# A change to a kernel

A Trainium2 kernel in raw Bass. Each change is traced through the code before it is run; then its result is given, and at the end why.

## The inputs

From the reference program:

~~~python
D_MODEL = 1024
BATCH = 1
SEQ = 512
DEPTH = 2
PLE_DIM = 256
MLA_HEADS = 8
MLA_NOPE = 64
MLA_ROPE = 32
MLA_V = 64
MLA_QK = MLA_NOPE + MLA_ROPE
MLA_Q_LORA = 384
MLA_KV_LORA = 128
ROPE_THETA = 10000.0
Q_BLOCK = 128
FNET_GROUPS = 4
GQA_Q_HEADS = 8
GQA_KV_HEADS = 2
GQA_GROUP = GQA_Q_HEADS // GQA_KV_HEADS
GQA_HEAD_DIM = 64
WINDOW = 128
WIN_BLOCK = 128
FFN_DIM = -(-8 * D_MODEL // (3 * 256)) * 256
RMS_EPS = 1e-6
IN_SPLITS = (MLA_Q_LORA, MLA_KV_LORA, MLA_ROPE,
             GQA_Q_HEADS * GQA_HEAD_DIM, GQA_KV_HEADS * GQA_HEAD_DIM, GQA_KV_HEADS * GQA_HEAD_DIM,
             D_MODEL, D_MODEL, D_MODEL)
IN_COLS = sum(IN_SPLITS)
HEAD_DIM = 64
A_HEADS = 8
B_HEADS = 4
DILATED_CONFIGS = ((128, 1), (512, 4), (2048, 16))
MAX_WINDOW = 2048
A_WIDTH = A_HEADS * HEAD_DIM
B_QK_WIDTH = B_HEADS * 2 * HEAD_DIM
B_V_WIDTH = B_HEADS * 2 * HEAD_DIM
ATTN_IN = 3 * A_WIDTH + 2 * B_QK_WIDTH + B_V_WIDTH
ATTN_OUT = A_WIDTH + B_V_WIDTH
LRU_WIDTH = D_MODEL
def setup_inputs(seed=0):
    out = dict(first_inputs(seed))
    for name, value in second_inputs(seed + 1).items():
        if name != "x":
            out[name + "_2"] = value
    return out
def setup_inputs(seed=0):
    import zlib
    import numpy as np
    out = dict(_drawn_inputs(seed))
    spreads = {}
    factors = {'mla_q_norm': 4.023,
     'gqa_sink': 5.316,
     'attn_norm_2': 6.695,
     'a_q_norm_2': 8.0,
     'a_k_norm_2': 8.0,
     'b_q_norm_2': 8.0,
     'b_k_norm_2': 8.0,
     'b_sub_norm_2': 8.0,
     'b_lam_q1_2': 7.848,
     'b_lam_k1_2': 8.0,
     'rec_norm_2': 8.0,
     'rec_conv_b_2': 5.307,
     'rec_gate_a_b_2': 58.297,
     'rec_gate_x_b_2': 56.971,
     'ffn_norm_2': 5.825,
     'ffn_conv_b_2': 8.0}
    for name, (base, spread) in spreads.items():
        noise = np.random.default_rng([zlib.crc32(name.encode()), seed]).standard_normal(out[name].shape)
        drawn = base * np.exp(spread * noise) if base else spread * noise
        out[name] = __import__('jax').numpy.asarray(drawn.astype(out[name].dtype))
    for name, factor in factors.items():
        out[name] = (out[name] * factor).astype(out[name].dtype)
    return out
~~~

## The kernel

This version passes the check below. Parts that the changes do not touch are left out, as marked.

~~~python
from contextlib import ExitStack
import numpy as np
import concourse.bass as bass
from concourse import mybir
P = 128
SEQ = 512
ST = SEQ // P
DM = 1024
DT = DM // P
LAYERS = 2
FFN1 = 2816
FT1 = FFN1 // P
FFN2 = 3 * DM
FT2 = FFN2 // P
MLA_H, MLA_QK, MLA_NOPE, MLA_ROPE, MLA_V = 8, 96, 64, 32, 64
Q_LORA, KV_LORA = 384, 128
QT = Q_LORA // P
HD = 64
# ... lines 19 to 27 left out
FGROUP = 256
FGROUPS = DM // FGROUP
UH = SEQ // 2 + 2
# ... lines 31 to 52 left out
    at, n = {}, 0
# ... lines 54 to 63 left out
    for name, tiles in names:
        at[name] = n
# ... lines 66 to 123 left out
class Stage:
# ... lines 125 to 127 left out
        self.kind, self.reps, self.units, self.tiles, self.per = kind, reps, units, tiles, per
        self.u0, self.t0, self.base = u0, t0, base
# ... lines 130 to 132 left out
        self.first, self.last, self.op, self.mode, self.heads, self.comps = first, last, op, mode, heads, comps
        self.out, self.l, self.proj, self.rope, self.qk, self.att = out, l, proj, rope, qk, att
        self.norm, self.taps = norm, taps
    def at(self, signal, k, r=0):
        return self.base.get(signal, 0) + r * self.per.get(signal, 0) + k
    def unit(self, j, r=0):
        return self.u0 + r * self.units + j
    def bank(self, k):
        return (self.t0 + k) % BANKS
    def use(self, k, r=0):
        return (self.t0 + k) // BANKS + r * (self.tiles // BANKS)
def plan():
    steps, count = [], {}
    at = [0, 0]
    def add(kind, reps=1, units=0, tiles=0, per=(), **opt):
        st = Stage(kind, reps, units, tiles, dict(per), u0=at[0], t0=at[1], base=dict(count), **opt)
        at[0] += reps * units
        at[1] += reps * tiles
        for k, v in st.per.items():
            count[k] = count.get(k, 0) + reps * v
        steps.append(st)
        return st
    def norm(rb, width, where="now"):
        return add("norm", per={k: 1 for k in ("norm_summed", "mean_square_ready", "factors_ready", "factors_spread", "factor_rows_ready")}, rb=rb, width=width, where=where)
    def operand(src, dst, gain, n, stat, y=None, gy=None, t=0, made=None):
        per = {"operand_hi_ready": n, "operand_ready": n}
# ... lines 159 to 162 left out
        return add("operand", per=per, src=src, dst=dst, gain=gain, n=n, stat=stat, y=y, gy=gy, t=t, made=made)
    def need(kt):
        return count["operand_ready"] - kt
    def branch(kt, src, first, last, op=None, norms=()):
        op, per = need(kt) if op is None else op, {"gate_ready": 2} | ({} if first else {"product_ready": 2})
        if last:
            per |= {"operand_hi_ready": 2, "operand_ready": 2}
        return add("branch", 4, 4, 4, per, kt=kt, src=src, first=first, last=last, op=op, norm=norms)
# ... lines 171 to 176 left out
        per = {}
# ... lines 178 to 181 left out
    def attention(mode, heads, comps, out, **opt):
        n = heads * comps * ST
        per = {k: n for k in ("scores_ready", "neg_max_ready", "exp_ready", "inverse_ready", "probs_ready", "probs_turned", "turned_copied")}
        per |= {"item_multiplied": n}
        per |= {"gqa": {"sink_exp_ready": n, "sink_added": n}, "mla": {"max_ready": n}, "dilated": {"bias_scaled": heads}, "diff": {"lambda_applied": n}}[mode]
# ... lines 187 to 190 left out
        return add("attention", tiles=heads, per=per, mode=mode, heads=heads, comps=comps, out=out, **opt)
    add("init", tiles=DT, per={"rows_turned": DT, "dft_hi_ready": 1, "dft_lo_ready": 1})
    for l in range(LAYERS):
        operand("X", "H", f"norm_mix_pre{l}", DT, True, **(dict(made=steps[0]) if l == 0 else {}), **(dict(y="YP", gy=f"norm_ple{l - 1}") if l else {}))
        op = need(DT)
        n = norm("X", DM, "inner")
        f = add("fourier", tiles=2 * ST + 2 * FGROUPS + 1, per={"channels_transformed": 8, "tokens_transformed": 9, "operand_hi_ready": 8, "dft_loaded": 32, "nyquist_cleared": 2, "nyquist_loaded": 16}, op=op, norm=n, l=l)
        if l == 0:
            add("tables1", per={"table_stepped": 16, "table_looked_up": 8})
        add("fourier_branch", units=2 * DT, tiles=3 * DT, per={"weights_folded": 2 * DT, "gate_ready": DT, "unfolded": DT, "product_ready": DT}, made=f)
        pr = add("proj", units=11, tiles=12, per={"keys_cleared": 1, "keys_copied": 4, "values_turned": 1})
        attention("gqa", GQA_H, 1, "OC", l=l, proj=pr)
        need_oc = need(GQA_H // 2)
        operand("CQ", "CQ", f"mla_q_norm{l}", QT, True, made=pr)
        nq = norm("Q", Q_LORA, "inner")
        operand("CQ", "CQ", f"mla_kv_norm{l}", 1, True, t=QT, made=pr)
        nk = norm("K", KV_LORA, "inner")
        need_cq = need(QT + 1)
        branch(GQA_H // 2, "OC", False, False, need_oc, (nq, nk))
        heads = add("mla_heads", units=5, tiles=20, per={"part_multiplied": 4 + 11}, op=need_cq)
        rp = add("rope", tiles=MLA_H + 1, per={"rope_rotated": 9, "cos_applied": 9, "rope_added": 9, "rope_keys_spread": 1}, proj=pr, heads=heads)
        attention("mla", MLA_H, 1, "OA", l=l, rope=rp)
        branch(MLA_H // 2, "OA", False, True)
        out_y("MG", DT, "YH")
        norm("Y", DM)
        operand("X", "H", f"norm_ffn_pre{l}", DT, True, y="YH", gy=f"norm_mix_post{l}")
        op = need(DT)
        n = norm("X", DM, "inner")
        add("swiglu", FT1 // 2, 4, 4, {"gate_ready": 2, "product_ready": 2, "operand_hi_ready": 2, "operand_ready": 2}, op=op, norm=n)
        out_y("F1", FT1, "YH")
        norm("Y", DM)
        add("ple_in", tiles=2, per={"ple_loaded": 16, "ple_turned": 2, "operand_hi_ready": 2, "operand_ready": 2}, l=l)
        operand("X", "H", None, DT, False, y="YH", gy=f"norm_ffn_post{l}")
        add("zero", per={"sum_cleared": 1})
        add("ple", 4, 4, 4, {"product_ready": 2, "square_ready": 2, "square_added": 2}, op=need(DT + 2))
        norm("Y", DM)
    operand("X", "H", "attn_norm_20", DT, True, y="YP", gy=f"norm_ple{LAYERS - 1}")
    op = need(DT)
    n = norm("X", DM, "inner")
# ... lines 230 to 236 stand in the diff
    residual("O2", DT, "ffn_norm_20")
    def conv_ffn(l, gain):
        op = need(DT)
        n = norm("X", DM, "inner")
        add("zero_u", per={"zeros_set": 1}, taps=3)
        add("conv_ffn", FT2 // 2, 4, 4, {"conv_begun": 4, "conv_tap_added": 8, "gate_ready": 2, "product_ready": 2, "operand_hi_ready": 2, "operand_ready": 2}, l=l, op=op, norm=n)
        residual("F2", FT2, gain)
    conv_ffn(0, "rec_norm_20")
    op = need(DT)
    n = norm("X", DM, "inner")
    add("zero_u", per={"zeros_set": 1}, taps=4)
    add("rec_conv", 2, 4, 4, {"conv_begun": 4, "conv_tap_added": 12, "operand_hi_ready": 4, "operand_ready": 4}, op=op, norm=n)
    add("rec_lru", units=2 + DT, tiles=3 * DT, per={"part_multiplied": 14, "gate_ready": DT, "decay_abs_ready": 1, "decay_exp_ready": 1, "decay_stepped": LP_STEPS, "decay_ready": 8, "tanh_ready": 8, "decay_squared": 8, "decay_rest_ready": 8,
# ... lines 250 to 252 left out
    add("out", tiles=8, per={"rows_turned": 8, "output_stored": 16 * ST})
    return steps
STEPS = plan()
def build(nc, wall, wnyq, xin, pin, posi, posc, cols, consts, gmask, dft, dftc, dil, lamv, out_):
    with ExitStack() as ctx:
# ... lines 258 to 268 left out
        X = place("X", [P, DT, SEQ])
# ... lines 270 to 272 left out
        HQ = place("HQ", [P, 16, SEQ], at=h_at)
# ... lines 274 to 285 left out
        RC = {k: place(f"RC{k}", [P, 16]) for k in "XYQK"}
        MX, NM, SM, RS, ES = (place(n, [P, 4]) for n in ("MX", "NM", "SM", "RS", "ES"))
# ... lines 288 to 302 left out
        def work(name, shape, at, dt=F32):
            return place(name, shape, dt, at=s_at + int(at * KB))
        XROWS = work("XROWS", [P, ST, DM], 0)
        POSI, POSC_I = work("POSI", [P, SEQ], 64, I32), work("POSC_I", [P, ST], 66, I32)
        POSF, POSC = work("POSF", [P, SEQ], 68), work("POSC", [P, ST], 70)
        ANG, TURN = work("ANG", [P, SEQ], 72), work("TURN", [P, SEQ], 74)
        GM, TDRAW = work("GM", [P, 3 * P], 76), work("TDRAW", [P, 2, FGROUP], 32)
        DFT, PG = work("DFT", [P, 2, ST, UH], 0), work("PG", [P, ST, FGROUPS, FGROUP], 9)
        OBH, OBL = work("OBH", [P, DT, UH], 25, F32R), work("OBL", [P, DT, UH], 33.5, F32R)
        WF, WN, NY = work("WF", [P, FOLDED, 2 * FGROUPS * P], 42), work("WN", [P, DM], 50), work("NY", [P, UH], 54)
        MG = work("MG", [P, DT, SEQ], 80)
        CQ, QC, K2 = work("CQ", [P, 4, SEQ], 0), work("QC", [P, 4, SEQ], 30), work("K2", [P, 4, SEQ], 38)
        VCT, VR, KRAW = work("VCT", [P, SEQ], 58), work("VR", [P, ST, P], 60), work("KRAW", [P, SEQ], 12)
        RBQ, RBK = work("RBQ", [P, SEQ], 8), work("RBK", [P, SEQ], 10)
        PT, BT = work("PT", [P, TURNED, SEQ], 14), work("BT", [P, 2, ST, 3 * P], 46)
        CQH, CQL = work("CQH", [P, 4, SEQ], 14, F32R), work("CQL", [P, 4, SEQ], 22, F32R)
        QA, KA, VA = work("QA", [P, MLA_H, SEQ], 30), work("KA", [P, MLA_H, SEQ], 46), work("VA", [P, ST, SEQ], 0)
        OCH, OCL = work("OCH", [P, 4, SEQ], 62, F32R), work("OCL", [P, 4, SEQ], 70, F32R)
        OAH, OAL = work("OAH", [P, 4, SEQ], 62, F32R), work("OAL", [P, 4, SEQ], 70, F32R)
        MGH, MGL = work("MGH", [P, DT, SEQ], 14, F32R), work("MGL", [P, DT, SEQ], 30, F32R)
        F1H, F1L = work("F1H", [P, FT1, SEQ], 0, F32R), work("F1L", [P, FT1, SEQ], 44, F32R)
        POH, POL, PROWS = work("POH", [P, 2, SEQ], 0, F32R), work("POL", [P, 2, SEQ], 4, F32R), work("PROWS", [P, ST, PLE], 8)
        YP = work("YP", [P, DT, SEQ], 16)
        QKV, PT2 = work("QKV", [P, ST, 3 * DM], 0), work("PT2", [P, TURNED, SEQ], 48)
# ... lines 327 to 332 stand in the diff
        RT, IT = work("RT", [P, DT, SEQ], 64), work("IT", [P, DT, SEQ], 80)
        DECAY = work("DECAY", [P, DT, SEQ], 32)
        ROH, ROL = work("ROH", [P, DT, SEQ], 16, F32R), work("ROL", [P, DT, SEQ], 48, F32R)
        YROWS = work("YROWS", [P, ST, DM], 0)
        pair = {"H": (HH, HL), "OB": (OBH, OBL), "OC": (OCH, OCL), "OA": (OAH, OAL), "MG": (MGH, MGL), "CQ": (CQH, CQL),
                "F1": (F1H, F1L), "O2": (O2H, O2L), "F2": (F2H, F2L), "RO": (ROH, ROL)}
        source = {"X": X, "CQ": CQ, "YH": YH, "YP": YP}
        RB = {"X": RBX, "Y": RBY, "Q": RBQ, "K": RBK}
        ps = [ctx.enter_context(nc.psum_tensor(f"ps{b}", [P, SEQ], F32)) for b in range(8)]
        score_ps, turn_ps, stat_ps = ps[4:6], ps[6:8], ps[7]
        raw = [sem(f"raw{s}") for s in range(SLOTS)]
        wt_hi, wt_lo = sem("wt_hi"), sem("wt_lo")
        unit_used = sem("unit_used")
        bank_free = [sem(f"bank_free{b}") for b in range(BANKS)]
# ... lines 347 to 350 left out
        S = {}
# ... lines 352 to 355 left out
        for st in STEPS:
            for name in st.per:
                sig(name)
        def repeat(e, st, body, peel=0):
# ... lines 360 to 378 left out
        def half(h, n=HD):
            return slice((h % 2) * n, (h % 2) * n + n)
# ... lines 381 to 385 left out
        def _(sp):
# ... lines 387 to 390 left out
            with sp.Fori(0, left) as i:
                for s in range(SLOTS):
                    sp.wait_ge(unit_used, i * SLOTS + s + 1)
                    sp.dma_start(WRAW[:, s, :], wall[bass.ds((i + 1) * SLOTS + s, 1)].rearrange("o p n -> (o p) n"))\
                      .then_inc(raw[s], 16)
            for u in range(SLOTS + left * SLOTS, NU):
                sp.wait_ge(unit_used, u - SLOTS + 1)
                sp.dma_start(WRAW[:, u % SLOTS, :], wall[u]).then_inc(raw[u % SLOTS], 16)
        @block.tensor
        def _(pe):
# ... lines 401 to 406 left out
            def tile(st, j, k, r, src, kt, k0=0, ready=None, start=True, stop=True):
# ... lines 408 to 417 left out
                mm.then_inc(unit_used, 1)
            def norm(st):
# ... lines 420 to 429 left out
            def init(st):
# ... lines 431 to 439 left out
            def fourier(st):
# ... lines 441 to 475 left out
            def fourier_branch(st):
                f = st.made
                for n in range(DT):
# ... lines 479 to 496 left out
                    mm.then_inc(unit_used, 1)
            def branch(st):
                def body(r):
                    for j in range(4):
# ... lines 501 to 504 left out
                        if isinstance(r, int) and r == 0 and j < len(st.norm):
                            norm(st.norm[j])
# ... lines 507 to 515 left out
            def mla_heads(st):
                hi, lo = pair["CQ"]
                k = 0
                for j in range(4):
                    weights(st.unit(j))
                    s = st.unit(j) % SLOTS
                    for c in range(2):
# ... lines 523 to 529 left out
                        mm.then_inc(S["part_multiplied"] if c == 0 else unit_used, 1)
# ... lines 531 to 539 left out
                for t in range(ST):
# ... lines 541 to 547 left out
                    pe.matmul(o, hi[:, QT, at], wlo, start=False, stop=True).then_inc(S["part_multiplied"] if t < ST - 1 else unit_used, 1)
                    k += 1
            def rope(st):
# ... lines 551 to 561 left out
            def attention(st):
                mode = st.mode
                items = attention_items(st)
                pt = PT if mode in ("gqa", "mla") else PT2
                def operands(h, c, t):
                    a, b = spans(mode, t)
                    at, ks = slice(t * P, (t + 1) * P), slice(a * P, b * P)
                    if mode == "gqa":
                        kv = h // (GQA_H // 2)
                        return QC[:, h // 2, at], K2[:, 2 * kv + h % 2, ks]
# ... lines 572 to 579 stand in the diff
                    if mode == "mla":
                        return VA[:, kt, h // 2 * P:(h // 2 + 1) * P]
                    if mode == "dilated":
                        return QKV[:, kt, 4 * SEQ + h // 2 * P:4 * SEQ + (h // 2 + 1) * P]
                    return QKV[:, kt, 5 * SEQ + h * P:5 * SEQ + (h + 1) * P]
                pe.wait_ge(S["factor_rows_ready"], st.at("factor_rows_ready", 0))
                if mode == "gqa":
# ... lines 587 to 592 stand in the diff
                for i in range(len(items) + DEPTH + 1):
                    if i < len(items):
                        h, c, t = items[i]
                        free = "exp_ready" if mode == "mla" else "scores_read"
                        if i >= 2:
                            pe.wait_ge(S[free], st.at(free, i - 1))
                        else:
                            if st.at("exp_ready", 0) > 0:
                                pe.wait_ge(S["exp_ready"], st.at("exp_ready", 0))
                        if mode == "dilated":
                            pe.wait_ge(bank_free[st.qk.bank(h // 2)], st.qk.use(h // 2) + 1)
                            pe.wait_ge(bank_free[st.qk.bank(4 + h // 2)], st.qk.use(4 + h // 2) + 1)
                        if mode == "diff":
                            pe.wait_ge(bank_free[st.qk.bank(8 + h)], st.qk.use(8 + h) + 1)
                            pe.wait_ge(bank_free[st.qk.bank(12 + h)], st.qk.use(12 + h) + 1)
# ... lines 608 to 641 left out
            def loop_h(st):
                def body(r):
                    first = isinstance(r, int) and r == 0
                    for j in range(4):
                        tile(st, j, j, r, pair["H"], DT, ready=st.op if first and j == 0 and st.norm is not None else None)
                        if first and j == 0 and st.norm is not None:
                            norm(st.norm)
                repeat(pe, st, body, 1)
            def qkv(st):
                def body(r):
                    first = isinstance(r, int) and r == 0 and st.norm is not None
                    for m in range(st.units // 2):
# ... lines 654 to 670 left out
                        mm.then_inc(unit_used, 2)
                        if first and m == 0:
                            norm(st.norm)
                repeat(pe, st, body, 1)
            def qk_norm(st):
                for f in range(16):
                    pe.wait_ge(bank_free[st.bank(f)], st.use(f))
                    pe.wait_ge(S["qk_normed"], st.at("qk_normed", (f // 4) * 4 + 4))
                    c0 = f * P
                    for s in range(ST):
                        mm = pe.transpose(ps[st.bank(f)][:, s * P:(s + 1) * P], QKV[:, s, c0:c0 + P], IDENT[:, :])
                    mm.then_inc(S["qk_turned"], 1)
            def sub_norm(st):
# ... lines 684 to 714 left out
            def rec_lru(st):
                k = 0
                for j in range(2):
                    weights(st.unit(j))
                    s = st.unit(j) % SLOTS
                    for n in range(DT):
# ... lines 721 to 723 left out
                        three(ps[st.bank(k)][:, :], (slice(None), s, slice(n * P, (n + 1) * P)), XRH[:, n, :], XRL[:, n, :],
                              True, True).then_inc(S["part_multiplied"] if n < DT - 1 else unit_used, 1)
# ... lines 726 to 738 left out
            does = dict(init=init, fourier=fourier, fourier_branch=fourier_branch, branch=branch, proj=proj, mla_heads=mla_heads, rope=rope,
                        attention=attention, out_y=out_y, residual=out_y, swiglu=loop_h, conv_ffn=loop_h, rec_conv=loop_h, qkv=qkv, qk_norm=qk_norm, sub_norm=sub_norm, ple_in=ple_in, ple=ple,
# ... lines 741 to 747 left out
        def _(act):
            def split_of(st, j, r=0):
# ... lines 750 to 753 left out
                if isinstance(r, int) and n + r * st.units in FOLDS:
                    f = FOLDS[n + r * st.units]
                    act.wait_ge(S["weights_folded"], 2 * f + 2)
                    act.activation(WHI[:, s, :], WF[:, f % FOLDED, :], ACT.Copy).then_inc(wt_hi, 1)
# ... lines 758 to 760 left out
                act.activation(WHI[:, s, :], WRAW[:, s, :], ACT.Copy).then_inc(wt_hi, 1)
# ... lines 762 to 766 left out
            def init(st):
# ... lines 768 to 773 left out
                act.activation(TDH[:, :, :], TDRAW[:, :, :], ACT.Copy).then_inc(S["dft_hi_ready"], 1)
# ... lines 775 to 785 left out
            def operand(st):
# ... lines 787 to 793 left out
                for i in range(st.n):
# ... lines 795 to 797 left out
                    scale = dict(scale=col(st.gain, i)) if st.gain else {}
                    act.activation(hi[:, t, :], src[:, t, :], ACT.Copy, **scale).then_inc(S["operand_hi_ready"], 1)
                    if st.stat:
                        square(st, src[:, t, :], i)
            def norm(st):
                act.wait_ge(S["factors_spread"], st.at("factors_spread", 1))
                act.activation(RB[st.rb][:, :], stat_ps[:, :], ACT.Copy).then_inc(S["factor_rows_ready"], 1)
            def fourier(st):
# ... lines 806 to 809 left out
                if st.u0 == 0:
                    for u in range(AHEAD):
                        if u in FOLDS:
                            act.wait_ge(S["weights_folded"], 2 * FOLDS[u] + 2)
                            act.activation(WHI[:, u, :], WF[:, FOLDS[u] % FOLDED, :], ACT.Copy).then_inc(wt_hi, 1)
                        else:
                            act.wait_ge(raw[u], 16)
                            act.activation(WHI[:, u, :], WRAW[:, u, :], ACT.Copy).then_inc(wt_hi, 1)
                for k in range(2 * ST):
                    pair_, s = k // ST, k % ST
                    act.wait_ge(S["channels_transformed"], st.at("channels_transformed", k + 1))
                    act.activation(PG[:, s, 2 * pair_:2 * pair_ + 2, :], ps[st.bank(k)][:, :].rearrange("p (g n) -> p g n", g=2),
                                   ACT.Copy, scale=RC["X"][:, s:s + 1]).then_inc(bank_free[st.bank(k)], 1)
                for i in range(2 * FGROUPS):
                    k = COLS_EVEN + i
                    act.wait_ge(S["tokens_transformed"], st.at("tokens_transformed", i + 1))
                    act.activation(OBH[:, i, :], ps[st.bank(k)][:, 0:UH], ACT.Copy).then_inc(S["operand_hi_ready"], 1)
                k = NYQUIST
                act.wait_ge(S["tokens_transformed"], st.at("tokens_transformed", 9))
                act.activation(NY[0:FGROUPS, :], ps[st.bank(k)][0:FGROUPS, 0:UH], ACT.Copy).then_inc(bank_free[st.bank(k)], 1)
            def fourier_branch(st):
                for n in range(DT):
# ... lines 832 to 836 left out
                    act.wait_ge(unit_used, st.unit(2 * n + 1) + 1)
                    if n >= 2:
                        act.wait_ge(bank_free[st.bank(k - 7)], st.use(k - 7) + 1)
                    act.activation(TM[:, n % 2, 0:UH], ps[st.bank(k)][:, 0:UH], ACT.Copy).then_inc(bank_free[st.bank(k)], 1)
# ... lines 841 to 852 left out
            def proj(st):
                for j in range(11):
                    act.wait_ge(unit_used, st.unit(j))
# ... lines 856 to 859 left out
            def mla_heads(st):
                for j in range(4):
                    act.wait_ge(unit_used, st.unit(j))
                    split_of(st, j)
                act.wait_ge(unit_used, st.unit(4))
                split_of(st, 4)
                for t in range(ST):
# ... lines 867 to 869 left out
                    else:
                        act.wait_ge(unit_used, st.unit(4) + 1)
                    act.activation(VA[:, t, :], ps[st.bank(k)][:, :], ACT.Copy, scale=RC["K"][:, t:t + 1])\
                       .then_inc(bank_free[st.bank(k)], 1)
            def rope(st):
                act.wait_ge(S["rope_added"], st.at("rope_added", 1))
                src = KRAW[MLA_NOPE:MLA_QK, :].rearrange("p (o s) -> p o s", o=1).to_broadcast([MLA_ROPE, MLA_H, SEQ])
                act.activation(KA[MLA_NOPE:MLA_QK, :, :], src, ACT.Copy).then_inc(S["rope_keys_spread"], 1)
            def attention(st):
# ... lines 879 to 882 left out
                for i in range(len(items) + DEPTH):
                    if i < len(items):
# ... lines 885 to 889 left out
                        if mode == "mla":
                            if i >= 4:
                                act.wait_ge(S["probs_turned"], st.at("probs_turned", i - 3))
                            act.activation(SG[:, s, 0:w], score_ps[i % 2][:, 0:w], ACT.Exp, bias=NM[:, s:s + 1],
                                           scale=MLA_QK ** -0.5, accum_out=SM[:, s:s + 1]).then_inc(S["exp_ready"], 1)
# ... lines 895 to 908 left out
                    if mode != "diff":
                        for p in range(st.heads // 2):
                            if i == min((2 * p + 2) * ST + DEPTH + 3, len(items) + DEPTH - 1):
                                act.wait_ge(bank_free[st.bank(2 * p)], st.use(2 * p) + 1)
                                act.wait_ge(bank_free[st.bank(2 * p + 1)], st.use(2 * p + 1) + 1)
                                act.activation(hi[:, p, :], TM[:, p % 2, :], ACT.Copy).then_inc(S["operand_hi_ready"], 1)
            def out_y(st):
                n = st.units // 4
                def body(r):
                    for j in range(st.units):
                        k = j // n
                        act.wait_ge(unit_used, st.unit(j if j % n == n - 1 else j - 1, r) + 1)
                        if j % n == n - 1:
                            act.wait_ge(S["square_added"], st.at("square_added", k - 1, r))
                            act.activation(tile_of(r * 4 + k, source[st.y]), ps[st.bank(k)][:, :], ACT.Copy)
# ... lines 924 to 926 left out
            def residual(st):
                n = st.units // 4
                def body(r):
                    for j in range(st.units):
                        k = j // n
                        if j % n == n - 1 and st.gain:
# ... lines 933 to 935 left out
                            act.activation(tile_of(t, HH), tile_of(t, X), ACT.Copy, scale=col(st.gain, t)).then_inc(S["operand_hi_ready"], 1)
                            act.activation(SQ[:, k % 2, :], tile_of(t, X), ACT.Square).then_inc(S["square_ready"], 1)
                        else:
                            act.wait_ge(unit_used, st.unit(j, r))
                        split_of(st, j, r)
                repeat(act, st, body, 0 if st.u0 + st.reps * st.units + AHEAD < NU else st.reps)
            def swiglu(st):
                def body(r):
                    for j in range(4):
# ... lines 945 to 947 left out
                        else:
                            act.wait_ge(S["product_ready"], st.at("product_ready", 1 + j // 2, r))
                            act.activation(tile_of(r * 2 + j // 2, F1H), TM[:, j // 2, :], ACT.Copy).then_inc(S["operand_hi_ready"], 1)
                        split_of(st, j, r)
                repeat(act, st, body)
            def ple_in(st):
                act.dma_start(PROWS[:, :, :], pin[st.l].rearrange("o (s p) d -> p (o s) d", p=P)).then_inc(S["ple_loaded"], 16)
                for t in range(2):
                    act.wait_ge(S["ple_turned"], st.at("ple_turned", t + 1))
                    act.activation(TM[:, t, :], ps[st.bank(t)][:, :], ACT.Copy).then_inc(bank_free[st.bank(t)], 1)
                    act.wait_ge(bank_free[st.bank(t)], st.use(t) + 1)
                    act.activation(POH[:, t, :], TM[:, t, :], ACT.Copy).then_inc(S["operand_hi_ready"], 1)
            def ple(st):
                def body(r):
                    for j in range(4):
                        k = j // 2
                        act.wait_ge(unit_used, st.unit(j, r) + 1)
                        if j % 2 == 0:
                            act.wait_ge(S["product_ready"], st.at("product_ready", k - 1, r))
                        act.activation(SG[:, j, :], ps[st.bank(j)][:, :], ACT.Sigmoid if j % 2 else ACT.Copy)\
# ... lines 968 to 978 left out
            def qkv(st):
                def body(r):
                    for m in range(st.units // 2):
                        split_of(st, 2 * m, r)
                        for s in range(ST):
# ... lines 984 to 986 left out
                            if s == 2:
                                act.wait_ge(unit_used, st.unit(2 * m + 1, r) + 1)
                            c = (st.n + r * 2 + m) * 2 * P
                            dst = QKV[:, s, c:c + 2 * P] if isinstance(c, int) else QKV[:, s, bass.ds(c, 2 * P)]
                            a = act.activation(dst, ps[st.bank(k)][:, (s % 2) * 2 * P:(s % 2 + 1) * 2 * P], ACT.Copy,
                                               scale=RC["X"][:, s:s + 1])
# ... lines 993 to 1002 left out
                                c0 = (n // 4) * SEQ
                                act.activation(SQ[:, n % 2, :], QKV[:, n % 4, c0:c0 + SEQ], ACT.Square).then_inc(S["qk_square_ready"], 1)
                repeat(act, st, body)
            def qk_norm(st):
                for k in range(BANKS):
                    act.wait_ge(bank_free[st.bank(k)], st.use(k))
                act.wait_ge(S["qk_factors_stepped"], st.at("qk_factors_stepped", 1))
                act.activation(VQ[:, :], VQ[:, :], ACT.Sqrt).then_inc(S["qk_factors_stepped"], 1)
# ... lines 1011 to 1017 stand in the diff
                    act.activation(PT2[:, h, :], UB[:, h, :], ACT.Square).then_inc(S["out_square_ready"], 1)
                for h in range(DIFF_H):
                    act.wait_ge(bank_free[st.bank(h)], st.use(h) + 1)
                    act.activation(O2H[:, 4 + h, :], UB[:, h, :], ACT.Copy).then_inc(S["operand_hi_ready"], 1)
            def conv_tail(st, k, r, w, bias, taps):
                act.wait_ge(bank_free[st.bank(k)], st.use(k, r) + 1)
                act.activation(SG[:, k, :], U[:, k, taps - 1:taps - 1 + SEQ], ACT.Identity, scale=w, bias=bias).then_inc(S["conv_begun"], 1)
            def conv_ffn(st):
                def body(r):
                    for j in range(4):
# ... lines 1028 to 1032 left out
                        else:
                            act.wait_ge(S["product_ready"], st.at("product_ready", 1 + j // 2, r))
                            act.activation(tile_of(r * 2 + j // 2, F2H), SG[:, j, :], ACT.Copy).then_inc(S["operand_hi_ready"], 1)
                        split_of(st, j, r)
                repeat(act, st, body)
            def rec_conv(st):
                def body(r):
                    for j in range(4):
# ... lines 1041 to 1043 left out
                        act.activation(tile_of(t, XRH), tile_of(t, XR), ACT.Copy).then_inc(S["operand_hi_ready"], 1)
                        split_of(st, j, r)
                repeat(act, st, body)
            def rec_lru(st):
                act.wait_ge(S["decay_abs_ready"], st.at("decay_abs_ready", 1))
                act.activation(LR[:, 1, :], LR[:, 0, :], ACT.Exp, scale=-1.0).then_inc(S["decay_exp_ready"], 1)
                for j in range(2):
                    dst, bias = ((RT, "rec_gate_a_b_20"), (IT, "rec_gate_x_b_20"))[j]
                    for n in range(DT):
# ... lines 1053 to 1055 left out
                        else:
                            act.wait_ge(unit_used, st.unit(j) + 1)
# ... lines 1058 to 1061 left out
                for n in range(DT):
                    if n == 0:
                        act.wait_ge(bank_free[st.bank(15)], st.use(15) + 1)
                    act.activation(DECAY[:, n, :], RT[:, n, :], ACT.Exp, scale=LR[:, 3, n:n + 1]).then_inc(S["decay_ready"], 1)
                    act.activation(RT[:, n, :], RT[:, n, :], ACT.Tanh, scale=LR[:, 3, n:n + 1]).then_inc(S["tanh_ready"], 1)
# ... lines 1067 to 1072 left out
                for n in range(DT):
                    act.wait_ge(S["decay_rest_ready"], st.at("decay_rest_ready", n + 1))
                    act.activation(RT[:, n, :], RT[:, n, :], ACT.Sqrt, scale=-1.0).then_inc(S["root_ready"], 1)
                split_of(st, 5)
                for n in range(DT + 1):
# ... lines 1078 to 1080 left out
                    if n:
                        act.wait_ge(S["product_ready"], st.at("product_ready", n))
                        act.activation(ROH[:, n - 1, :], GG[:, n - 1, :], ACT.Copy).then_inc(S["operand_hi_ready"], 1)
                    if n < 4:
                        split_of(st, 6 + n)
            def out(st):
                for k in range(DT):
                    s, hf = k // 2, k % 2
                    act.wait_ge(S["rows_turned"], st.at("rows_turned", k + 1))
                    act.activation(YROWS[:, s, hf * SEQ:(hf + 1) * SEQ], ps[st.bank(k)][:, :], ACT.Copy)\
# ... lines 1091 to 1097 left out
            does = dict(init=init, tables1=tables1, operand=operand, norm=norm, fourier=fourier, fourier_branch=fourier_branch, branch=branch, proj=proj, mla_heads=mla_heads,
                        rope=rope, attention=attention, out_y=out_y, residual=residual, swiglu=swiglu, ple_in=ple_in,
                        ple=ple, tables2=tables2, qkv=qkv, qk_norm=qk_norm, sub_norm=sub_norm, conv_ffn=conv_ffn,
                        rec_conv=rec_conv, rec_lru=rec_lru, out=out)
            for st in STEPS:
                if st.kind in does:
                    does[st.kind](st)
        @block.vector
        def _(dve):
            def init(st):
# ... lines 1108 to 1144 left out
            def operand(st):
# ... lines 1146 to 1166 left out
            def norm(st):
# ... lines 1168 to 1196 left out
            def fourier(st):
# ... lines 1198 to 1206 left out
            def fourier_branch(st):
                mid = SEQ // 2
                dve.wait_ge(S["factor_rows_ready"], st.at("factor_rows_ready", 0))
                for n in range(DT):
                    fold_of(st, 2 * n)
                    dve.wait_ge(unit_used, st.unit(2 * n) + 1)
# ... lines 1213 to 1231 left out
            def branch(st):
                dve.wait_ge(S["factor_rows_ready"], st.at("factor_rows_ready", 0))
                def body(r):
                    for j in range(4):
                        dve.wait_ge(unit_used, st.unit(j, r) + 1)
# ... lines 1237 to 1247 left out
            def proj(st):
# ... lines 1249 to 1254 left out
                for k in range(len(dst)):
                    dve.wait_ge(unit_used, st.unit(k) + 1)
# ... lines 1257 to 1265 left out
                dve.wait_ge(unit_used, st.unit(10) + 1)
                scaled(st, 10, 0, KRAW[MLA_NOPE:MLA_QK, :], ps[st.bank(10)][0:MLA_ROPE, :], RBX[0:MLA_ROPE, :])
            def mla_heads(st):
                for h in range(MLA_H):
                    if h % 2 == 0:
                        dve.wait_ge(S["part_multiplied"], st.at("part_multiplied", h // 2 + 1))
                    else:
                        dve.wait_ge(unit_used, st.unit(h // 2) + 1)
# ... lines 1274 to 1278 left out
            def rope(st):
# ... lines 1280 to 1287 left out
            def attention(st):
                mode = st.mode
                items = attention_items(st)
                for i in range(len(items) + DEPTH + 1):
# ... lines 1292 to 1332 left out
                    for h in range(st.heads):
                        if i == min(((h + 1) * st.comps) * ST + DEPTH + 2, len(items) + DEPTH):
# ... lines 1335 to 1341 left out
                            dve.tensor_copy(TM[half(h), (h // 2) % 2, :], ps[st.bank(h)][rows, :]).then_inc(bank_free[st.bank(h)], 1)
# ... lines 1343 to 1354 left out
            def residual(st):
                n = st.units // 4
                def body(r):
                    for k in range(4):
                        t = r * 4 + k
                        dve.wait_ge(unit_used, st.unit(n * k + n - 1, r) + 1)
# ... lines 1361 to 1366 left out
            def swiglu(st):
                dve.wait_ge(S["factor_rows_ready"], st.at("factor_rows_ready", 0))
                def body(r):
                    for j in range(4):
                        k = j // 2
                        dve.wait_ge(unit_used, st.unit(j, r) + 1)
# ... lines 1373 to 1415 left out
            def qk_norm(st):
                dve.wait_ge(S["qk_square_summed"], st.at("qk_square_summed", 0))
                dve.tensor_scalar(VQ[:, :], VQ[:, :], 1.0 / HD, EPS, ALU.mult, ALU.add).then_inc(S["qk_factors_stepped"], 1)
                dve.wait_ge(S["qk_factors_stepped"], st.at("qk_factors_stepped", 2))
                dve.reciprocal(VQ[:, :], VQ[:, :]).then_inc(S["qk_factors_stepped"], 1)
                dve.wait_ge(S["qk_factors_stepped"], st.at("qk_factors_stepped", 3))
                for n in range(16):
                    c, s = n // 4, n % 4
                    c0 = c * SEQ
                    v = QKV[:, s, c0:c0 + SEQ].rearrange("p (a c) -> p a c", c=HD)
                    f = VQ[:, n * 8:(n + 1) * 8].rearrange("p (a o) -> p a o", o=1).to_broadcast([P, 8, HD])
                    dve.tensor_tensor(v, v, f, ALU.mult).then_inc(S["qk_normed"], 1)
            def sub_norm(st):
# ... lines 1429 to 1447 left out
            def conv_ffn(st):
                dve.wait_ge(S["factor_rows_ready"], st.at("factor_rows_ready", 0))
                dve.wait_ge(S["zeros_set"], st.at("zeros_set", 0))
                def body(r):
                    for j in range(4):
                        t = r * 2 + j // 2
                        c = t + (FT2 if j % 2 else 0)
                        dve.wait_ge(unit_used, st.unit(j, r) + 1)
# ... lines 1456 to 1463 left out
            def rec_conv(st):
                dve.wait_ge(S["factor_rows_ready"], st.at("factor_rows_ready", 0))
                dve.wait_ge(S["zeros_set"], st.at("zeros_set", 0))
                def body(r):
                    for j in range(4):
                        t = r * 4 + j
                        dve.wait_ge(unit_used, st.unit(j, r) + 1)
# ... lines 1471 to 1475 left out
            def rec_lru(st):
# ... lines 1477 to 1506 left out
                for k in range(DT):
                    dve.wait_ge(unit_used, st.unit(2 + k) + 1)
# ... lines 1509 to 1520 left out
            does = dict(init=init, tables1=tables1, operand=operand, norm=norm, zero=zero, fourier=fourier, fourier_branch=fourier_branch, branch=branch, proj=proj,
# ... lines 1522 to 1524 left out
            for st in STEPS:
                if st.kind in does:
                    does[st.kind](st)
        @block.gpsimd
        def _(pool):
# ... lines 1530 to 1540 left out
            def init(st):
                pool.wait_ge(cst, 3)
            def fourier(st):
                pool.memset(WN[:, :], 0.0).then_inc(S["nyquist_cleared"], 1)
                pool.memset(NY[:, :], 0.0).then_inc(S["nyquist_cleared"], 1)
                if st.u0 == 0:
# ... lines 1547 to 1550 left out
            def units(st):
# ... lines 1552 to 1554 left out
                last = st.u0 + st.reps * st.units + AHEAD >= NU
                repeat(pool, st, body, st.reps if last or st.kind == "ple" else 0)
            def operand(st):
# ... lines 1558 to 1574 left out
            def norm(st):
                pool.wait_ge(S["mean_square_ready"], st.at("mean_square_ready", 1))
                pool.tensor_tensor(RC[st.rb][:, 0:ST], VAR[:, 0:ST], NEGH[:, 0:ST], ALU.pow).then_inc(S["factors_ready"], 1)
            def rope(st):
                at = slice(MLA_NOPE, MLA_QK)
                pool.wait_ge(wt_lo, st.u0 + AHEAD)
# ... lines 1581 to 1585 left out
            def attention(st):
                def bias_of(h):
# ... lines 1588 to 1595 left out
                    elif st.mode != "mla":
                        n = h if st.mode == "dilated" else DIL_H + h
                        slope = -float(np.float32(2.0 ** (-8.0 * (n + 1) / (DIL_H + DIFF_H))))
                        row = 0 if st.mode == "dilated" else 2
                        pool.tensor_scalar(BT2[:, h % 2, :], DIL[:, row, :], slope, 1.0, ALU.mult, ALU.mult)\
                            .then_inc(S["bias_ready" if st.mode == "diff" else "bias_scaled"], 1)
                        if st.mode == "dilated":
                            pool.wait_ge(S["bias_scaled"], st.at("bias_scaled", h + 1))
                            pool.tensor_tensor(BT2[:, h % 2, :], BT2[:, h % 2, :], DIL[:, 1, :], ALU.add).then_inc(S["bias_ready"], 1)
                per_head = st.comps * ST
                bias_of(0)
                for n, (h, c, t) in enumerate(attention_items(st)):
                    if n % per_head == 0 and h + 1 < st.heads:
                        bias_of(h + 1)
                    a, b = spans(st.mode, t)
                    done = "lambda_applied" if st.mode == "diff" else "inverse_ready"
# ... lines 1612 to 1621 stand in the diff
                elif st.units:
                    units(st)
def packed_weights(inputs):
    w = np.zeros((NU, P, BLOCKS * P), np.float32)
    for n, (name, layer, r0, rows, c0, cols) in enumerate(UNITS):
        a = inputs[name.split()[0]][layer]
        if rows == 0:
            w[n] = a.transpose(1, 0, 2).reshape(P, BLOCKS * P)
# ... lines 1630 to 1653 left out
def tables():
# ... lines 1655 to 1666 left out
    n, half = np.arange(SEQ), np.arange(UH)
    ang = 2 * np.pi * ((n[:, None] * half[None, :]) % SEQ) / SEQ
    scale = 1.0 / np.sqrt(SEQ * FGROUP)
    dft = np.stack([np.cos(ang), np.where(half % (SEQ // 2) == 0, 0.0, np.sin(ang))])
    dft = (dft * scale).astype(f)
# ... lines 1672 to 1676 left out
    seen = (delta >= 0) * ((delta <= P) * 1 + (delta % 4 == 0) * 1 + (delta % 16 == 0) * 1)
    dil = np.stack([np.where(seen > 0, delta, MASKED), np.log(np.maximum(seen, 1)), np.where(delta >= 0, delta, MASKED)], 1).astype(f)
    return consts, gmask, dft, dftc, dil
def kernel(**inputs):
# ... lines 1681 to 1686 left out
    arrays = dict(wall=packed_weights(inputs), wnyq=np.ascontiguousarray(inputs["w_branch_b"][:, P::FGROUP, :]), xin=inputs["x"], pin=inputs["p"], posi=pos,
# ... lines 1688 to 1695 left out
~~~

## The check

Each version is built for the chip and then run in the instruction-level simulator with its race detector on. The run must end, and the outputs must be finite and agree with the reference within bounds. A version can fail by a data race, a semaphore race, a deadlock, NaN or inf, wrong values, a read of memory that it has not written, or a refusal by the build. The simulator fills memory that was never written with NaN and refuses most reads of bytes that still belong to an earlier tile. The race detector takes semaphore waits and drains, with what follows from them, as order. Queue order serves between TensorE's matmuls and transposes, except in the row-tile case below; on another engine it does not order a compute instruction's write after an earlier compute instruction's read, whatever the distance. It also counts as data races, when nothing orders them, two engines on one PSUM bank and 32-partition quadrant, reads included; two matmuls from different row tiles of one tiling mode into one bank and quadrant; and two Pool instructions in which different Q7 cores both read or both write the same 16 partitions, the cores being counted from each operand's start partition. A wait on an engine's compute instruction covers its earlier compute instructions. Most reads of SBUF or PSUM bytes last written under another tensor's name are refused, padding included.

## Change 1, to the kernel above

~~~diff
--- before.py
+++ after.py
@@ -230,7 +230,7 @@
     add("tables2", per={"tables_loaded": 32, "tables_stepped": 7, "lambda_exp_ready": 1})
     add("qkv", 4, 4, 4, {"part_multiplied": 2}, op=op, norm=n)
     add("qkv", 1, 8, 8, {"part_multiplied": 4, "qk_square_ready": 16, "qk_square_summed": 16}, n=8, op=op)
-    qk = add("qk_norm", tiles=16, per={"qk_factors_stepped": 3, "qk_normed": 16, "qk_turned": 16})
+    qk = add("qk_norm", tiles=16, per={"qk_factors_stepped": 3, "qk_normed": 16, "qk_turned": 16, "qk_keys_cleared": 4})
     attention("dilated", DIL_H, 1, "O2", l=0, qk=qk)
     diff = attention("diff", DIFF_H, 2, "U", l=0, qk=qk)
     add("sub_norm", tiles=4, att=diff, per={"out_square_ready": 4, "out_squares_summed": 1, "out_mean_ready": 1, "out_factors_ready": 1, "out_factors_spread": 4, "operand_hi_ready": 4, "operand_ready": 4})
@@ -327,6 +327,7 @@
         BT2 = work("BT2", [P, 2, SEQ], 96)
         VQ = work("VQ", [P, P], 48)
         O2H, O2L = work("O2H", [P, DT, SEQ], 64, F32R), work("O2L", [P, DT, SEQ], 80, F32R)
+        KAX, KBX = work("KAX", [P, 4, SEQ], 72), work("KBX", [P, 4, SEQ], 88)
         F2H, F2L = work("F2H", [P, FT2, SEQ], 0, F32R), work("F2L", [P, FT2, SEQ], 48, F32R)
         GG, XR = work("GG", [P, DT, SEQ], 0), work("XR", [P, DT, SEQ], 16)
         XRH, XRL = work("XRH", [P, DT, SEQ], 32, F32R), work("XRL", [P, DT, SEQ], 48, F32R)
@@ -572,8 +573,8 @@
                     if mode == "mla":
                         return QA[0:MLA_QK, h, at], KA[0:MLA_QK, h, ks]
                     if mode == "dilated":
-                        return HQ[half(h), h // 2, at], HQ[half(h), 4 + h // 2, ks]
-                    return HQ[half(c), 8 + h, at], HQ[half(c), 12 + h, ks]
+                        return HQ[:, h // 2, at], KAX[:, h // 2, ks] if h % 2 else HQ[:, 4 + h // 2, ks]
+                    return HQ[:, 8 + h, at], KBX[:, h, ks] if c else HQ[:, 12 + h, ks]
                 def values(h, kt):
                     if mode == "gqa":
                         return VR[:, kt, :]
@@ -587,6 +588,8 @@
                     pe.wait_ge(bank_free[st.proj.bank(11)], st.proj.use(11) + 1)
                     pe.wait_ge(bank_free[st.proj.bank(7)], st.proj.use(7) + 1)
                     pe.wait_ge(S["keys_copied"], st.proj.at("keys_copied", 4))
+                if mode == "dilated":
+                    pe.wait_ge(S["qk_keys_cleared"], st.qk.at("qk_keys_cleared", 4))
                 if mode == "mla":
                     pe.wait_ge(S["rope_added"], st.rope.at("rope_added", 9))
                     pe.wait_ge(S["rope_keys_spread"], st.rope.at("rope_keys_spread", 1))
@@ -1011,7 +1014,14 @@
                 for f in range(16):
                     act.wait_ge(S["qk_turned"], st.at("qk_turned", f + 1))
                     g = (GQ[:, 0:1], col("a_k_norm_20"), GQ[:, 1:2], col("b_k_norm_20"))[f // 4]
-                    act.activation(HQ[:, f, :], ps[st.bank(f)][:, :], ACT.Copy, scale=g).then_inc(bank_free[st.bank(f)], 1)
+                    if f == 4:
+                        act.wait_ge(S["qk_keys_cleared"], st.at("qk_keys_cleared", 4))
+                    if f // 4 % 2 == 0:
+                        act.activation(HQ[:, f, :], ps[st.bank(f)][:, :], ACT.Copy, scale=g).then_inc(bank_free[st.bank(f)], 1)
+                        continue
+                    second = (KAX if f < 8 else KBX)[half(1), f % 4, :]
+                    act.activation(HQ[half(0), f, :], ps[st.bank(f)][half(0), :], ACT.Copy, scale=g[half(0), :])
+                    act.activation(second, ps[st.bank(f)][half(1), :], ACT.Copy, scale=g[half(1), :]).then_inc(bank_free[st.bank(f)], 1)
             def sub_norm(st):
                 for h in range(DIFF_H):
                     act.wait_ge(bank_free[st.att.bank(h)], st.att.use(h) + 1)
@@ -1612,10 +1622,14 @@
                     pool.wait_ge(S[done], st.at(done, n + 1))
                     p = SG[:, n % 4, 0:(b - a) * P]
                     pool.tensor_scalar(p, p, RS[:, n % 4:n % 4 + 1], 1.0, ALU.mult, ALU.mult).then_inc(S["probs_ready"], 1)
+            def qk_norm(st):
+                pool.wait_ge(unit_used, st.u0)
+                for keys in (HQ[:, 4:8, :], HQ[:, 12:16, :], KAX[:, :, :], KBX[:, :, :]):
+                    pool.memset(keys, 0.0).then_inc(S["qk_keys_cleared"], 1)
             def sub_norm(st):
                 pool.wait_ge(S["out_mean_ready"], st.at("out_mean_ready", 1))
                 pool.tensor_tensor(RC["Y"][:, :], VAR[:, :], NEGH[:, :], ALU.pow).then_inc(S["out_factors_ready"], 1)
-            does = dict(init=init, fourier=fourier, operand=operand, norm=norm, rope=rope, attention=attention, sub_norm=sub_norm)
+            does = dict(init=init, fourier=fourier, operand=operand, norm=norm, rope=rope, attention=attention, qk_norm=qk_norm, sub_norm=sub_norm)
             for st in STEPS:
                 if st.kind in does:
                     does[st.kind](st)
~~~

### Trace

1. The hunks in order.
- Plan: `qk_norm` gains the semaphore `qk_keys_cleared`, 4 increments.
- Buffers: `KAX` and `KBX`, each [128, 4, 512] fp32, at work offsets 72 and 88 KiB.
- TensorE `operands`: score matmuls contract over all 128 partitions; odd heads or `c = 1` read `KAX`/`KBX`, the others `HQ[:, 4:8]`, `HQ[:, 12:16]`.
- TensorE `attention`: the dilated mode waits for `qk_keys_cleared` at 4.
- ScalarE `qk_norm`: a wait at `f == 4`; key tiles 4 to 7 and 12 to 15 are evacuated in two halves, the second carrying the `bank_free` increment.
- Pool: a new `qk_norm` with one wait on `unit_used` and four memsets, entered in `does`.

2. Placement. Each new buffer is 4 × 512 × 4 = 8192 bytes per partition. `KAX` covers 72 to 80 KiB and `KBX` 88 to 96 KiB. `O2H` spans 64 to 80 with 2 KiB per tile, so `KAX` lies on `O2H[:, 4:8]`. `O2L` spans 80 to 96, so `KBX` lies on `O2L[:, 4:8]`. `BT2` starts at 96, so nothing grows. `QKV` takes 0 to 48, `VQ` and `PT2` start at 48; `PT2` has `TURNED` tiles of 2 KiB and sits below `O2H` at 64 for up to 8 tiles. The value of `TURNED` is left out.

3. Do the aliases collide with `O2`? The dilated attention writes `hi[:, p, :]` for p in `range(st.heads // 2)`, that is 0 to 3 with 8 heads: 64 to 72 KiB, below `KAX`. `O2H[:, 4 + h, :]` is written in ScalarE `sub_norm`, after `act.wait_ge(bank_free[st.att.bank(h)], st.att.use(h) + 1)` on the differential attention's output banks. Those banks are freed after matmuls that TensorE issued later than every dilated score matmul, and a wait on an engine's compute instruction covers its earlier compute instructions. `KAX` is therefore dead before the overwrite. `KBX` is last read by score item 31 of the differential attention; the line that writes `O2L[:, 4:8]` is in the left-out vector `sub_norm`. The printed `O2H` write there depends on `out_squares_summed` chains through TensorE, which come after that read. After `sub_norm`, all eight tiles of `O2H` have been written under their own name before `residual("O2", …)` reads them.

4. What do the memsets on `HQ` overwrite? `HQ` is placed `at=h_at`, 32 KiB, the region of the `H` operand pair. Its last readers are the `qkv` matmuls. `pool.wait_ge(unit_used, st.u0)` with `qk_norm` having no units makes `st.u0` the count after the last `qkv` unit. In TensorE `qkv` the last matmul of each unit pair carries `mm.then_inc(unit_used, 2)`, so the value is met exactly by the final matmul: first stage 4 × 4 = 16 units, second 8, target is the base plus 24. The Trainium skill, "TensorE: Matmul & The Clock Gate", states that matmuls finish in program order, so every read of `H` is done. The ScalarE and VectorE writes of `H` preceded those matmuls. Closed by that wait.

5. What lay at 72 to 80 and 88 to 96 before? `POSF`, `ANG`, `TURN`, `GM` belong to the first tables; `OAL` (70 to 78), `MG` (80 to 96) and `F1L` (44 to 88) belong to the layer loop. `GM` at 76 was already overlaid by `OCL` (70 to 78). All were consumed by matmuls or by producers that fed matmuls before the last `qkv` unit, so the same wait orders them. `YP` (16 to 32) is clear of both ranges. `tables2` loads `DIL` and the lambda values; their placement is left out, and no printed `work` line puts them in these ranges.

6. Can the Pool wait be met? Pool's `units` for the second `qkv` stage prepares weights `AHEAD` units in front, so the low halves for all `qkv` units are issued before `qk_norm` is reached. TensorE needs nothing from Pool later in the queue to finish those units. Previously Pool skipped the stage (`st.units` is 0), so no old work is dropped. ScalarE at `f == 4` waits for 4 increments that depend only on `unit_used`; TensorE transposes 4 and onward do not block Pool. No cycle.

7. The four memsets among themselves. All start at partition 0 and span 128 partitions, so each Q7 core writes its own 16 partitions, and the four ranges are disjoint in bytes. The previous Pool instruction is a weight split into another buffer; the next is `bias_of(0)` into `BT2` at 96. All targets are SBUF, legal for Pool. Both waits on `qk_keys_cleared` ask for 4, the full count; the base is 0, as the stage appears once. No partial value can satisfy them.

8. ScalarE loop by hand. f = 0 to 3: `f // 4 % 2 == 0`, full copy to `HQ[:, f]`, not touched by a memset. These tiles also overlay `H`; ScalarE waits on `qk_turned`, from transposes after the `qkv` matmuls. f = 4: wait for the clears, then `HQ[0:64, 4]` from PSUM partitions 0 to 63 and `KAX[64:128, 0]` from 64 to 127. f = 7: `HQ[0:64, 7]`, `KAX[64:128, 3]`. f = 8 to 11: full copies. f = 12: `HQ[0:64, 12]`, `KBX[64:128, 0]`; f = 15 ends on `KBX[64:128, 3]`. The wait at f = 4 stands before f = 12 in the queue as well, so each write follows its memset. Input, scale and output share a start partition, 0 or 64. `col` is left out; its use as a per-partition scale indicates a [128, 1] access pattern that `g[half(1), :]` can slice.

9. Bank release. Each bank still receives one increment per tile, so `st.use` counts hold. The increment sits on the second activation; the check lets a wait on it cover the first. The next transpose into that bank waits `bank_free[st.bank(f)]` at `st.use(f)`, after both reads. Only ScalarE reads these banks in the stage.

10. Score values. Dilated h = 0: queries `HQ[:, 0]` hold head 0 in rows 0 to 63 and head 1 in 64 to 127; keys `HQ[:, 4]` hold head 0 above and zeros below, giving q0·k0 plus finite values times zero. h = 1: `KAX[:, 0]` has zeros above and head 1 below, giving q1·k1. h = 7: `HQ[:, 3]` with `KAX[:, 3]`. Differential h = 0, c = 0: `HQ[:, 8]` with `HQ[:, 12]`; h = 3, c = 1: `HQ[:, 11]` with `KBX[:, 3]`. The conditional binds only the second tuple element. The sums equal the old 64-row ones.

11. Order of those reads. The printed waits on `bank_free[st.qk.bank(h // 2)]` and `bank(4 + h // 2)`, and `bank(8 + h)`, `bank(12 + h)`, at `use + 1` cover the ScalarE writes. The zero halves are covered by the new wait before the dilated stage, which also precedes the differential stage on the TensorE queue. Every byte read was written under its own name: `KAX`, `KBX` and the `HQ` key tiles by full memsets. Shapes match the `gqa` form, K = 128, fp32 on both operands, and no 64-row tiles remain.

12. Weighing. No certain fault appears. The riskiest new access is the Pool memset over `HQ[:, 4:8]` and `HQ[:, 12:16]`, which destroys the `H` operand; `pool.wait_ge(unit_used, st.u0)` closes it. Second is the overwrite of `KBX` by `O2L[:, 4:8]`, resting on the `sub_norm` chain through TensorE. The version is expected to pass.

Verdict before the run: it passes the check (chance of passing: 85 in 100).

### Result

The version passed the check. It also gave the right result on a Trainium2 chip.

## Why change 1 passed

A near version failed with a data race:

~~~text
RaceCondition: Serialization hazard (Pool instruction with Q7 core 4 writing SBUF partitions 64-79 then Pool instruction with Q7 core 0 writing SBUF partitions 64-79): the earlier instruction is Pool instruction #646 and engine Pool is only synchronized with Pool instructions through #643 when the current instruction issues; two Q7 cores both reading, or both writing, the same 16 SBUF partitions at the same time can corrupt data and hang the Pool engine (seen on trn2 hardware). Make the Pool engine wait for the earlier instruction's completion before it issues the current one.
Earlier instruction:
[cut]
~~~

From that version to this one:

~~~diff
--- before.py
+++ after.py
@@ -1625,5 +1625,5 @@
             def qk_norm(st):
                 pool.wait_ge(unit_used, st.u0)
-                for keys in (HQ[half(1), 4:8, :], HQ[half(1), 12:16, :], KAX[half(0), :, :], KBX[half(0), :, :]):
+                for keys in (HQ[:, 4:8, :], HQ[:, 12:16, :], KAX[:, :, :], KBX[:, :, :]):
                     pool.memset(keys, 0.0).then_inc(S["qk_keys_cleared"], 1)
             def sub_norm(st):
~~~

The fragile place is Pool's new `qk_norm`: four memsets back to back, with no wait between them. The rule comes from the check's text and the message: two Pool instructions may not have different Q7 cores writing the same 16 partitions unless a wait or an explicit drain orders them, cores being counted from each operand's start partition.

The near version cleared only the halves that must be zero. `HQ[half(1), 4:8, :]` and `HQ[half(1), 12:16, :]` start at partition 64, so partitions 64-79 count as core 0's. The message names core 4 and then core 0 on 64-79. The earlier instruction, #646, is cut; it is likely a 128-partition Pool instruction from the stage before, such as a weight split, and the later one likely the first `HQ[half(1), …]` memset. `pool.wait_ge(unit_used, st.u0)` waits on TensorE and covered Pool only through #643.

Here `HQ[:, 4:8, :]`, `HQ[:, 12:16, :]`, `KAX[:, :, :]` and `KBX[:, :, :]` all start at partition 0, so 64-79 stay with core 4, as in the neighbouring instructions. The extra halves are rewritten by ScalarE after its `qk_keys_cleared` wait at `f == 4`.

The near version on a chip: not run.

The trace in hindsight. The forecast was right. Step 7 decided it: all four memsets start at partition 0 and span 128, so each core keeps its own partitions. Step 12 ranked the overwrite of `H` as the main risk, while the near version broke on the core rule of step 7.

One detail of step 5 is false: it lists `POSF` among what lay at 72 to 80 KiB, but `work("POSF", [P, SEQ], 68)` covers only 68 to 70 KiB. Nothing rests on it.

Left-out lines or guesses carried step 2 (`TURNED`), step 3 (the `O2L[:, 4:8]` write, `DIL_H` as 8), step 4 (extent of `H` under `HQ`), step 5 (`DIL` placement), step 6 (Pool `units` body), step 7 (the previous Pool instruction) and step 8 (`col`). The simulator pass settles these for the check; the chip run separately gave the right result.

To carry over. When Pool instructions are added without waits between them and their Pool neighbours, check each operand's start partition: a slice starting at 64 next to a 128-partition one starting at 0, both read or both written, puts two Q7 cores on the same 16 partitions.
